# A change to a kernel

A Trainium2 kernel in raw Bass. Each change is traced through the code before it is run; then its result is given, and at the end why.

## The inputs

From the reference program:

~~~python
D_MODEL = 1024
BATCH = 1
SEQ = 512
DEPTH = 2
HEAD_DIM = 64
N_TOK_HEADS = 12
TOK_W = N_TOK_HEADS * HEAD_DIM
N_MEM_HEADS = 4
MEM_W = N_MEM_HEADS * HEAD_DIM
MIX_W = TOK_W + MEM_W
N_MEM = 256
Q_BLOCK = 128
DECAY_LORA = 64
AAA_LORA = 64
GATE_LORA = 128
RWKV_SHIFT_W = 3 * TOK_W + DECAY_LORA + AAA_LORA + GATE_LORA
RWKV_IN_W = RWKV_SHIFT_W + MEM_W
FOX_IN_W = 4 * TOK_W + N_TOK_HEADS + MEM_W
N_EXPERTS = 64
TOP_K = 6
D_EXPERT = 256
D_SHARED = 256
ROUTED_SCALE = 2.5
EXPERT_BLOCK = 128
N_FOX_LAYERS = (DEPTH + 1) // 2
N_RWKV_LAYERS = DEPTH // 2
DEEPNORM_ALPHA = (2 * DEPTH) ** 0.25
DEEPNORM_BETA = (8 * DEPTH) ** -0.25
LN_EPS = 1e-5
GN_EPS = 64e-5
kernel_name = 'hybrid_fox_rwkv7_memxattn_moe_deepnorm'
~~~

The reference program's inputs, by name, type and shape:

~~~text
x: float32 [1, 512, 1024]
mem: float32 [1, 256, 1024]
mem_ln_g: float32 [1024]
mem_ln_b: float32 [1024]
w_mem_kv: float32 [1024, 512]
fox_w_in: float32 [1, 1024, 3340]
fox_b_f: float32 [1, 12]
rwkv_w_in: float32 [1, 1024, 2816]
rwkv_mu: float32 [1, 2560]
rwkv_w0: float32 [1, 768]
rwkv_w2: float32 [1, 64, 768]
rwkv_a0: float32 [1, 768]
rwkv_a2: float32 [1, 64, 768]
rwkv_g2: float32 [1, 128, 768]
rwkv_k_k: float32 [1, 768]
rwkv_k_a: float32 [1, 768]
rwkv_r_k: float32 [1, 12, 64]
rwkv_lnx_g: float32 [1, 768]
rwkv_lnx_b: float32 [1, 768]
w_out: float32 [2, 1024, 1024]
ln1_g: float32 [2, 1024]
ln1_b: float32 [2, 1024]
w_router: float32 [2, 1024, 64]
router_bias: float32 [2, 64]
w_exp_gate: float32 [2, 64, 1024, 256]
w_exp_up: float32 [2, 64, 1024, 256]
w_exp_down: float32 [2, 64, 256, 1024]
w_sh_gate: float32 [2, 1024, 256]
w_sh_up: float32 [2, 1024, 256]
w_sh_down: float32 [2, 256, 1024]
ln2_g: float32 [2, 1024]
ln2_b: float32 [2, 1024]
~~~

## The kernel

This version passes the check below. Parts that the changes do not touch are left out, as marked.

~~~python
from contextlib import ExitStack
import numpy as np
import concourse.bass as bass
from concourse import mybir
F32, BF16, I32, U32 = mybir.dt.float32, mybir.dt.bfloat16, mybir.dt.int32, mybir.dt.uint32
ALU, ACT, AX = mybir.AluOpType, mybir.ActivationFunctionType, mybir.AxisListType
P = 128
D = 1024
T = 512
NT = T // P
KD = D // P
DEPTH = 2
HD = 64
NH = 12
# ... lines 15 to 19 left out
TOPK = 6
FE = 256
# ... lines 22 to 26 left out
PASS_STEPS = 2
BY_VECTOR = 2
BY_TENSOR = TOPK - BY_VECTOR
# ... lines 30 to 33 left out
ALPHA = (2 * DEPTH) ** 0.25
# ... lines 35 to 40 left out
class Chain:
    def __init__(self, eng, sem, start=0):
        self.eng, self.sem, self.n = eng, sem, start
    def inc(self, ins):
        ins.then_inc(self.sem, 1)
        self.n = self.n + 1
        return ins
    def __call__(self, ins):
        self.inc(ins)
        self.eng.wait_ge(self.sem, self.n)
class Phase(ExitStack):
    def __init__(self, nc):
        super().__init__()
        self.nc, self.sems = nc, []
    def sem(self, name):
        self.sems.append(self.nc.alloc_semaphore(name=name))
        return self.sems[-1]
# ... lines 58 to 65 left out
def constants(K, scope):
    nc = K.nc
    def sb(name, shape, dt=F32):
        return scope.enter_context(nc.sbuf_tensor(name, shape, dt))
    K.ident = sb("ident", [P, P])
    K.before = sb("before", [P, P], BF16)
    K.ident16 = sb("ident16", [P, P], BF16)
    K.causal = sb("causal", [P, P], BF16)
    K.upto = sb("upto_f32", [P, P])
    K.ones = sb("ones_f32", [P, P])
    K.heads = sb("heads", [P, P])
    K.masks4 = sb("masks4", [P, 4 * P], BF16)
    K.level = sb("level", [P, 7, P], BF16)
    K.blocks = sb("blocks", [P, P // BW, BW], BF16)
    K.ones16 = sb("ones16", [P, P], BF16)
    K.iota_e = sb("iota_e", [P, E])
    K.iota_s = sb("iota_s", [P, T])
    K.iota_j = sb("iota_j", [P, TOPK])
    K.levels = sb("levels", [P, EXTRA])
    K.rev_e = sb("rev_e", [P, E])
    K.rev_col = sb("rev_col", [P, 1])
    K.rank_at = sb("rank_at", [P, E])
    K.is_sorted = sb("is_sorted", [P, 1])
    K.fixed_rank = sb("fixed_rank", [P, 1])
    K.e_col16 = sb("e_col16", [P, 1], BF16)
    K.slot_cols = sb("slot_cols", [P, NT, PAIRS, 4], BF16)
    K.rank = sb("rank", [P, NT, E])
    K.gates = sb("gates", [P, NT, TOPK])
    K.plan_pair = sb("plan_pair", [1, MAX_PASSES + 4], I32)
    K.plan_level = sb("plan_level", [1, MAX_PASSES + 4], I32)
    K.plan_slot = sb("plan_slot", [1, MAX_PASSES + 4], I32)
    K.plan_end = sb("plan_end", [1, PAIRS], I32)
    K.plan_turns = sb("plan_turns", [1, 1], I32)
    K.plan_expert = sb("plan_expert", [1, E], I32)
    scratch = sb("iota_scratch", [P, T], I32)
    K.constants_made = scope.enter_context(nc.semaphore("constants_made"))
    def make(pool):
        step = Chain(pool, K.constants_made)
# ... lines 104 to 112 left out
        step.inc(pool.affine_select(out=K.ident[:], in_=K.ident[:], compare_op=ALU.not_equal, fill=1.0, base=0,
                                    pattern=[[-1, P]], channel_multiplier=1))
        K.ident_made = step.n
        step.inc(pool.affine_select(out=K.ident16[:], in_=K.ident16[:], compare_op=ALU.not_equal, fill=1.0, base=0,
                                    pattern=[[-1, P]], channel_multiplier=1))
        step.inc(pool.affine_select(out=K.causal[:], in_=K.causal[:], compare_op=ALU.is_ge, fill=-1e30, base=0,
                                    pattern=[[-1, P]], channel_multiplier=1))
        step.inc(pool.affine_select(out=K.upto[:], in_=K.upto[:], compare_op=ALU.is_ge, fill=0.0, base=0,
                                    pattern=[[1, P]], channel_multiplier=-1))
        step.inc(pool.affine_select(out=K.before[:], in_=K.before[:], compare_op=ALU.is_ge, fill=0.0, base=-1,
                                    pattern=[[1, P]], channel_multiplier=-1))
        for dst, pattern, base, mult in (
                (K.iota_s[:], [[1, T]], 0, 0), (K.iota_e[:], [[1, E]], 0, 0), (K.iota_j[:], [[1, TOPK]], 1, 0),
                (K.levels[:], [[SLOTS, EXTRA]], SLOTS, 0), (K.rev_e[:], [[-1, E]], E - 1, 0), (K.rev_col[:], [[0, 1]], E - 1, -1),
                (K.e_col16[:], [[0, 1]], 0, 1), (K.is_sorted[:], [[0, 1]], 0, 1), (K.rank_at[:, 0:FIXED], [[1, FIXED]], 2 * E, 0),
                (K.rank_at[:, FIXED:E], [[2, ROUNDS], [2 * ROUNDS, SORTED_PAIRS // ROUNDS], [1, 2]], 0, 0)):
# ... lines 129 to 155 left out
        K.all_made = step.n
    return make
class FirstPass:
    def __init__(self, K, L, scope):
        def sb(name, shape, dt):
            return scope.enter_context(K.nc.sbuf_tensor(f"first_{name}{L}", shape, dt, side="right"))
        def sem(name):
            return scope.enter_context(K.nc.semaphore(f"first_{name}{L}"))
        self.K = K
        self.x = sb("x", [P, D], F32)
        self.onehot = sb("onehot", [P, NT, 2, SLOTS], BF16)
        self.tok_f, self.tok, self.ahead = sb("tok_f", [P, 1], F32), sb("tok", [P, 1], I32), sb("ahead", [P, 3], I32)
        self.cleared, self.onehot_made, self.slots_made, self.tok_made, self.index_made, self.gathered = (
            sem(n) for n in ("cleared", "onehot_made", "slots_made", "tok_made", "index_made", "gathered"))
        self.slots = K.banks[6][:, 0:4]
    def one_hot(self, dve):
        K = self.K
# ... lines 173 to 182 left out
    def index_rows(self, dve):
        dve.wait_ge(self.slots_made, 1)
        dve.tensor_scalar(self.tok_f[:], self.slots[:, 0:1], float(NOBODY), self.slots[:, 1:2], ALU.add, ALU.add).then_inc(self.tok_made, 1)
        dve.wait_ge(self.tok_made, 1)
        dve.tensor_copy(self.tok[:], self.tok_f[:])
        for a in range(2):
            half = slice(64 * a, 64 * a + 64)
            last = dve.tensor_tensor(self.ahead[half, 0:1], self.slots[half, 2 + a:3 + a], self.tok_f[half, :], ALU.add)
        last.then_inc(self.index_made, 1)
    def gather(self, pool, L):
        K = self.K
# ... lines 194 to 196 left out
        pool.wait_ge(self.index_made, 1)
# ... lines 198 to 200 left out
class SharedExpert:
    def __init__(self, K, L):
        self.room, self.gate_room = ExitStack(), ExitStack()
        scope = self.room
        self.hidden = scope.enter_context(K.nc.sbuf_tensor(f"sh_h{L}", [P, 2, T], F32, side="right"))
        self.w = scope.enter_context(K.nc.sbuf_tensor(f"w_shd{L}", [P, 2, D], F32, side="right"))
        self.src = K.in_["w_sh_down"][L].rearrange("(j p) d -> p j d", p=P)
        self.first = FirstPass(K, L, self.room)
        self.gate = self.gate_room.enter_context(K.nc.sbuf_tensor(f"w_shg{L}", [P, KD * FE], F32, side="right"))
        self.gate_src = K.in_["w_sh_gate"][L].rearrange("(p k) f -> p (k f)", k=KD)
        self.loaded = scope.enter_context(K.nc.semaphore(f"w_shd{L}_loaded"))
        self.gate_loaded = scope.enter_context(K.nc.semaphore(f"w_shg{L}_loaded"))
    def load(self, eng):
        eng.dma_start(self.gate[:], self.gate_src).then_inc(self.gate_loaded, 16)
        eng.dma_start(self.w[:], self.src).then_inc(self.loaded, 16)
def routed_experts_tables(K, L, shared):
    nc, X, XT, ident = K.nc, K.X, K.XT, K.ident
    B = K.banks
    with Phase(nc) as scope:
        def sb(name, shape, dt=F32):
            return scope.enter_context(nc.sbuf_tensor(f"{name}{L}", shape, dt))
        def sem(name):
            return scope.sem(f"route{L}_{name}")
# ... lines 224 to 253 left out
        loaded, up_loaded = sem("loaded"), sem("up_loaded")
# ... lines 255 to 262 left out
        steps = sem("steps")
        with nc.Block() as block:
            @block.sync
            def _(sp):
                sp.dma_start(bias[:, 0, :], K.in_["router_bias"][L:L + 1, :].broadcast_to([P, E])).then_inc(loaded, 16)
# ... lines 268 to 277 left out
            def _(pe):
                def shared_products(gu, j):
# ... lines 280 to 282 left out
                    else:
                        pe.wait_ge(shared.gate_loaded, 16)
# ... lines 285 to 325 left out
            def _(dve):
                step = Chain(dve, steps)
                dve.wait_ge(loaded, 16)
# ... lines 329 to 336 left out
                dve.wait_ge(steps, step.n)
# ... lines 338 to 343 left out
                dve.wait_ge(steps, step.n)
                for t in range(NT):
                    step.inc(dve.tensor_tensor(hotw4[:, t], hot4[:, t], K.iota_j[:].unsqueeze(2).to_broadcast([P, TOPK, E]), ALU.mult))
                dve.wait_ge(steps, step.n)
# ... lines 348 to 361 left out
                step(dve.tensor_reduce(gsum[:, :, 0], K.gates[:], AX.X, ALU.add))
# ... lines 363 to 376 left out
                with nc.allow_low_precision(reason="multiples of 512 up to 2560 are exact in bfloat16"):
                    step.inc(dve.tensor_scalar(K.slot_cols[:, :, :, 2:4], at.rearrange("p t (i a) -> p t i a", a=2), float(T), -float(T), ALU.mult, ALU.add))
                dve.wait_ge(steps, step.n)
# ... lines 380 to 383 left out
                for t in range(NT):
                    step.inc(dve.scalar_tensor_tensor(K.rank[:, t, 0:E], B[5][:, t * E:(t + 1) * E], 1.0, mask[:, t, :], ALU.add, ALU.mult))
                dve.wait_ge(steps, step.n)
                step(dve.tensor_scalar_add(K.rank[:, :, 0:E], K.rank[:, :, 0:E], -1.0))
                shared.first.one_hot(dve)
                cnt = B[5][:, NT * E:(NT + 1) * E].rearrange("p (i a) -> p i a", a=2)
                step(dve.tensor_reduce(most[:, :, 0], cnt, AX.X, ALU.max))
                step(dve.tensor_tensor(over[:], most[:].to_broadcast([P, PAIRS, EXTRA]), K.levels[:].unsqueeze(1).to_broadcast([P, PAIRS, EXTRA]), ALU.is_gt))
                step(dve.tensor_reduce(n_extra[:], over[:], AX.X, ALU.add))
                step(dve.tensor_scalar_add(n_extra[:], n_extra[:], 1.0))
                step(dve.tensor_tensor_scan(end[:], n_extra[:], n_extra[:], 0.0, ALU.add, ALU.bypass))
                step(dve.tensor_scalar(turn[:], K.iota_s[:, 0:MAX_PASSES].rearrange("p (k u) -> p k u", u=2)[:, :, 0],
                                       end[:, PAIRS - 1:PAIRS], None, ALU.is_lt))
                step(dve.tensor_reduce(gsum[:, 0, :], turn[:], AX.X, ALU.add))
                step.inc(dve.tensor_copy(K.plan_turns[:], gsum[0:1, 0, :]))
                step(dve.scalar_tensor_tensor(gsum[:, 1, :], gsum[:, 0, :], 2.0, end[:, PAIRS - 1:PAIRS], ALU.mult, ALU.subtract))
                step(dve.tensor_scalar(end[:, 1:PAIRS], end[:, 1:PAIRS], gsum[:, 1, :], None, ALU.add))
# ... lines 401 to 403 left out
                step(dve.tensor_reduce(plan[:, 0:1], ended[:], AX.X, ALU.add))
                step(dve.tensor_reduce(evens[:], ended[:, 0:PAIRS - 1:2], AX.X, ALU.add))
                step(dve.scalar_tensor_tensor(plan[:, 1:2], evens[:], 2.0, plan[:, 0:1], ALU.mult, ALU.subtract))
                step(dve.tensor_tensor(ended[:], ended[:], end[:, 0:PAIRS - 1], ALU.mult))
                step(dve.tensor_reduce(plan[:, 2:3], ended[:], AX.X, ALU.max))
                step(dve.tensor_tensor(plan[:, 2:3], number, plan[:, 2:3], ALU.subtract))
                dve.tensor_scalar_min(plan[:, 2:3], plan[:, 2:3], float(EXTRA)).then_inc(planned, 1)
                shared.first.index_rows(dve)
# ... lines 412 to 416 left out
def load_expert(K, sp, L, e, slot, a, m):
# ... lines 418 to 420 left out
    sp.dma_start(K.W[:, slot, a, m, :], src).then_inc((K.w_gate, K.w_up, K.w_dn)[m][slot], 16)
def expert_loop(K, L, shared, out=None, next_weights=None):
    nc, B, ident = K.nc, K.banks, K.ident
    with Phase(nc) as scope:
        def sb(name, shape, dt=F32):
            return scope.enter_context(nc.sbuf_tensor(f"{name}{L}", shape, dt))
        def sem(name):
            return scope.sem(f"experts{L}_{name}")
        xt_room = K.XT[:].rearrange("p k t -> p (k t)")
        first = shared.first
        onehot = [first.onehot, sb("onehot1", [P, NT, 2, SLOTS], BF16)]
        tok_f = [first.tok_f, sb("tok_f1", [P, 1])]
        tok = [first.tok, sb("tok1", [P, 1], I32)]
        ahead = [sb("ahead0", [P, 3], I32), first.ahead]
        row = [sb(f"row{s}", [P, 1], I32) for s in range(2)]
        xg = [first.x[:], xt_room[:, D:2 * D]]
        xt = [xt_room[:, (2 + s) * D:(3 + s) * D].rearrange("p (k t) -> p k t", k=KD) for s in range(2)]
# ... lines 438 to 446 stand in the diff
        x_turned, xt_a, xt_d = sem("x_turned"), sem("xt_a"), sem("xt_d")
# ... lines 448 to 453 stand in the diff
            return eng.value_load(table[0:1, bass.ds(n, 1)] if not isinstance(n, int) else table[0:1, n:n + 1],
                                  min_val=0, max_val=most)
        def through(n, s):
            return 8 * (n - s) + 16
        def held(eng, value):
            return value if isinstance(value, int) else eng.to_reg(value)
# ... lines 460 to 473 left out
        def slot_rows(pe, s, n):
            pair = entry(pe, K.plan_pair, n, PAIRS - 1)
            wait_from(pe, index_made, n)
            pe.wait_ge(onehot_made, n + 1)
            for t in range(NT):
                last = pe.matmul(slots, onehot[s][:, t].rearrange("p a s -> p (a s)"),
# ... lines 480 to 482 left out
        def index_rows(dve, s, dst, n, step):
            dve.wait_ge(slots_made, n + 1)
            wait_from(dve, gathered[s], through(n - 2, s))
            step(dve.tensor_scalar(tok_f[s][:], slots[:, 0:1], float(NOBODY), slots[:, 1:2], ALU.add, ALU.add))
            dve.tensor_copy(tok[s][:], tok_f[s][:])
            for a in range(2):
                half = slice(64 * a, 64 * a + 64)
                last = dve.tensor_tensor(dst[half, :], slots[half, 2 + a:3 + a], tok_f[s][half, :], ALU.add)
            last.then_inc(index_made, 1)
        def gather(pool, s, n):
            value = held(pool, n + 1)
            pool.wait_ge(cleared, 1)
            pool.wait_ge(index_made, value)
# ... lines 496 to 498 left out
        def turn_x(pe, s, n):
            pe.wait_ge(gathered[s], through(n, s))
            xk = xg[s].rearrange("p (q k) -> p k q", k=KD)
            for k in range(KD):
                ins = pe.transpose(B[k // 4][:, (k % 4) * P:(k % 4 + 1) * P], xk[:, k, :], ident[:])
                if k % 4 == 3:
                    ins.then_inc(x_turned, 1)
        def keep_xt(eng, s, n, half):
            eng.wait_ge(x_turned, 2 * n + 1 + half)
            dst = xt_room[:, (2 + s) * D + half * 512:(2 + s) * D + half * 512 + 512]
            if half == 0:
                eng.activation(dst, B[0][:], ACT.Copy).then_inc(xt_a, 1)
            else:
                eng.tensor_copy(dst, B[1][:]).then_inc(xt_d, 1)
        def gate_up(pe, s, n, pair, w):
            pe.wait_ge(xt_a, n + 1)
            pe.wait_ge(xt_d, n + 1)
            wait_from(pe, hidden_done, n)
            for m, done in ((0, gate_done), (1, gate_up_done)):
                pe.wait_ge((K.w_gate, K.w_up)[m][w], pair * 16 + (K.w_base + 32 - 16 * w))
# ... lines 519 to 525 stand in the diff
            act.wait_ge(gate_done, n + 1)
            act.activation(sig[:], gate, ACT.Sigmoid).then_inc(sigmoid_done, 1)
        def hidden(dve, n, step):
            dve.wait_ge(sigmoid_done, n + 1)
            step(dve.tensor_tensor(gu[:], sig[:], gate, ALU.mult))
            dve.wait_ge(gate_up_done, n + 1)
            dve.tensor_tensor(h[:], gu[:], up, ALU.mult).then_inc(hidden_done, 1)
        def turn_h(pe, n):
            pe.wait_ge(hidden_done, n + 1)
            hk = h[:].rearrange("p (q j) -> p j q", j=2)
            for j in range(2):
                last = pe.transpose(B[3][:, j * P:(j + 1) * P], hk[:, j, :], ident[:])
            last.then_inc(h_turned, 1)
# ... lines 539 to 541 left out
        def down(pe, n, pair, w):
# ... lines 543 to 546 left out
            for half in range(2):
                for j in range(2):
                    for a in range(2):
                        at = j * D + half * 512
                        last = pe.matmul(B[5 + half][64 * a:64 * a + 64, :], ht[:, j, 64 * a:64 * a + 64],
                                         K.W[:, w, a, 2, at:at + 512], start=(j == 0), stop=(j == 1))
                last.then_inc(down_done, 1)
        def keep_y(eng, s, n, half):
            wait_from(eng, stored[s], through(n - 2, s))
            eng.wait_ge(down_done, 2 * n + 1 + half)
            dst = y[s][:, half * 512:half * 512 + 512]
            if half == 0:
                eng.activation(dst, B[5][:], ACT.Copy).then_inc(y_a, 1)
            else:
                eng.tensor_copy(dst, B[6][:]).then_inc(y_d, 1)
        def scatter(pool, s, n):
            value = held(pool, n + 1)
            pool.wait_ge(cleared, 1)
            pool.wait_ge(y_a, value)
            pool.wait_ge(y_d, value)
# ... lines 567 to 572 stand in the diff
                def refill(i, slot):
                    passes = sp.value_load(K.plan_end[0:1, bass.ds(i, 1)], min_val=1, max_val=MAX_PASSES)
                    experts = [sp.value_load(K.plan_expert[0:1, bass.ds(2 * i + 4 + a, 1)], min_val=0, max_val=E - 1) for a in range(2)]
                    used, used2 = held(sp, passes), held(sp, passes * 2)
                    sp.wait_ge(gate_done, 1)
                    sp.wait_ge(gate_done, used)
                    for a in range(2):
# ... lines 580 to 588 left out
                ending.load_early(sp)
# ... lines 590 to 592 left out
                ending.load(sp)
            @block.gpsimd
            def _(pool):
# ... lines 596 to 610 left out
                    pool.wait_ge(gathered[s], all_gathered)
                pool.memset(tok_f[0][:], 0.0).then_inc(ending.y_stored, 1)
            @block.tensor
            def _(pe):
                turn_x(pe, 0, 0)
                slot_rows(pe, 1, 1)
                def one_pass(n, u):
# ... lines 618 to 629 stand in the diff
                        from_slot(0)
                loop(pe, one_pass)
                ending.products(pe)
            @block.scalar
            def _(act):
                keep_xt(act, 0, 0, 0)
                def one_pass(n, u):
# ... lines 637 to 639 left out
                loop(act, one_pass)
                ending.scale(act)
            @block.vector
            def _(dve):
                step = Chain(dve, steps)
                one_hot(dve, 1, 1)
                keep_xt(dve, 0, 0, 1)
                index_rows(dve, 1, ahead[1][:, 1:2], 1, step)
                one_hot(dve, 0, 2)
                one_hot(dve, 1, 3)
                index_rows(dve, 0, ahead[1][:, 2:3], 2, step)
                start = step.n
# ... lines 652 to 659 stand in the diff
                    dve.tensor_copy(ahead[u][:, 0:2], ahead[1 - u][:, 1:3])
# ... lines 661 to 683 stand in the diff
        self.ln.load(sp)
        if self.next_weights is not None:
            self.next_weights.begin(sp)
    def load(self, sp):
        K, ln = self.K, self.ln
        sp.wait_ge(self.y_stored, 1)
        for t in range(NT):
            sp.dma_start(self.rows[:, t, BY_VECTOR:TOPK], self.y[t][:, BY_VECTOR:TOPK]).then_inc(self.loaded_t[t], 16)
            sp.dma_start(self.rows[:, t, 0:BY_VECTOR], self.y[t][:, 0:BY_VECTOR]).then_inc(self.loaded_v[t], 16)
        if self.out is not None:
            for t in range(NT):
                sp.wait_ge(ln.done, 2 * (t + 1))
# ... lines 696 to 722 stand in the diff
        if self.tiles is not None:
            self.tiles.turn(pe, self.ln, NT - 1)
    def sums(self, dve):
# ... lines 726 to 735 stand in the diff
            for half in range(2):
                dve.wait_ge(self.summed, 2 * t + half + 1)
                x = X[:, t, half * 512:(half + 1) * 512]
                step.inc(dve.tensor_tensor(x, x, B[2 * t + half][:], ALU.add))
            dve.wait_ge(self.added, step.n)
            self.ln.normalize(dve, X[:, t, :], t)
        if self.tiles is not None:
            self.tiles.copy_last(dve)
    def scale(self, act):
        K = self.K
        for t in range(NT):
            for j in range(BY_TENSOR):
                act.activation(self.diagonal[:, t, j, :], K.ident[:], ACT.Copy,
                               scale=K.gates[:, t, BY_VECTOR + j:BY_VECTOR + j + 1]).then_inc(self.diagonals, 1)
# ... lines 750 to 755 left out
class LayerNorm:
    def __init__(self, K, scope, name, g, b, room=None):
        nc = K.nc
        self.src = (g, b)
        if room is not None:
            self.g, self.b = room[:, 0:D], room[:, D:2 * D]
        else:
            self.g = scope.enter_context(nc.sbuf_tensor(f"{name}_g", [P, D], F32))
            self.b = scope.enter_context(nc.sbuf_tensor(f"{name}_b", [P, D], F32))
        self.stats = scope.enter_context(nc.sbuf_tensor(f"{name}_stats", [P, 2, 6], F32))
        four = scope.enter_context(nc.sbuf_tensor(f"{name}_mv", [P, 4], F32))
        self.mv, self.eps, self.rstd = four[:, 0:2], four[:, 2:3], four[:, 3:4]
        self.loaded = scope.sem(f"{name}_loaded")
        self.steps = scope.sem(f"{name}_steps")
        self.normal = scope.sem(f"{name}_normal")
        self.rooted = scope.sem(f"{name}_rooted")
        self.done = scope.sem(f"{name}_done")
    def load(self, eng):
        for dst, src in zip((self.g, self.b), self.src):
            eng.dma_start(dst[:], src.broadcast_to([P, D])).then_inc(self.loaded, 16)
    def normalize(self, dve, x, t):
        step = Chain(dve, self.steps, t * 3)
# ... lines 778 to 782 left out
        if t == 0:
            dve.wait_ge(self.loaded, 32)
# ... lines 785 to 789 left out
        dve.scalar_tensor_tensor(x, x, self.rstd, self.b[:], ALU.mult, ALU.add).then_inc(self.done, 2)
    def root(self, act, t):
        act.wait_ge(self.steps, 3 * t + 2)
        act.activation(self.rstd, self.mv[:, 1:2], ACT.Sqrt, bias=self.eps).then_inc(self.rooted, 1)
class TileTurner:
    def __init__(self, K, scope, name, banks):
        self.K, self.banks = K, banks
        self.turned = scope.sem(f"{name}_turned")
        self.by_act = scope.sem(f"{name}_by_act")
        self.by_dve = scope.sem(f"{name}_by_dve")
    def turn(self, pe, ln, t):
# ... lines 801 to 803 left out
        for half in range(2):
            bank = self.banks[2 * t + half]
            for q in range(4):
                last = pe.transpose(bank[:, q * P:(q + 1) * P], self.K.Xk[:, t, 4 * half + q, :], self.K.ident[:])
            last.then_inc(self.turned, 1)
    def parts(self, t, half):
        dst = self.K.XT[:, 4 * half:4 * half + 4, t * P:(t + 1) * P]
        return dst, self.banks[2 * t + half][:].rearrange("p (q t) -> p q t", q=4)
    def copy(self, act, t):
        for half in range(2 if t < NT - 1 else 1):
            act.wait_ge(self.turned, 2 * t + half + 1)
            act.activation(*self.parts(t, half), ACT.Copy).then_inc(self.by_act, 1)
# ... lines 816 to 822 left out
class Turner:
    def __init__(self, K, scope, name, src, dst, n_tiles, n_blocks=KD, n_banks=4):
        self.n_banks = n_banks
        self.K, self.dst, self.n_tiles, self.n_blocks, self.src = K, dst, n_tiles, n_blocks, src
        self.turned = scope.sem(f"{name}_turned")
        self.by_act = scope.sem(f"{name}_by_act")
        self.by_dve = scope.sem(f"{name}_by_dve")
# ... lines 830 to 843 left out
    def copy_even(self, act):
        for k in range(0, self.n_blocks, 2):
            act.wait_ge(self.turned, k + 1)
            act.activation(self.dst[:, k, :], self.K.banks[k % self.n_banks][:, 0:self.n_tiles * P], ACT.Copy).then_inc(self.by_act, 1)
    def copy_odd(self, dve):
        for k in range(1, self.n_blocks, 2):
            dve.wait_ge(self.turned, k + 1)
            dve.tensor_copy(self.dst[:, k, :], self.K.banks[k % self.n_banks][:, 0:self.n_tiles * P]).then_inc(self.by_dve, 1)
# ... lines 852 to 857 left out
def fox_layer(K, L, j, make_constants):
    nc, B, arena = K.nc, K.banks, K.arena
# ... lines 860 to 877 left out
    with Phase(nc) as scope:
        def sb(name, shape, dt=F32):
            return scope.enter_context(nc.sbuf_tensor(name, shape, dt))
        def sem(name):
            return scope.sem(f"foxin_{name}")
        NB = 4
# ... lines 884 to 893 left out
        loaded = [sem(f"loaded{s}") for s in range(NB)]
# ... lines 895 to 904 left out
        with nc.Block() as block:
            @block.sync
            def _(sp):
                for t in range(NT):
                    sp.dma_start(K.X[:, t, :], K.in_["x"][0, t * P:(t + 1) * P, :]).then_inc(x_loaded[t], 16)
                sp.dma_start(wf[:], w_in[:, :, 4 * TOKW:4 * TOKW + NH]).then_inc(loaded_f, 16)
                sp.dma_start(bf[:], K.in_["fox_b_f"][j].rearrange("(h a) -> h a", a=1)).then_inc(loaded_f, 16)
                for n, (kind, c) in enumerate(chunks):
# ... lines 913 to 922 left out
                    sp.dma_start(wc[n % NB][:], w_in[:, :, c0:c0 + WC]).then_inc(loaded[n % NB], 16)
# ... lines 924 to 933 left out
            def _(pe):
# ... lines 935 to 941 left out
                for n, (kind, c) in enumerate(chunks):
# ... lines 943 to 945 left out
                    else:
                        pe.wait_ge(loaded[n % NB], 16 * (n // NB + 1))
# ... lines 948 to 1038 left out
    with ExitStack() as scope:
        w_out = OutWeights(K, scope, L)
        attention(K, L, pairs, dict(qT=qT, kT=kT, v=v, sgT=sgT, qmT=qmT, probT=probT), w_out)
        shared = SharedExpert(K, L)
        output_projection(K, L, w_out, shared)
    return shared
class BlockSolver:
    def __init__(self, K, sems, name, heads):
        self.K, self.heads, self.name = K, heads, name
        self.rows = (heads.stop - heads.start) * NT * BLOCKS
        self.stored, self.loaded, self.steps, self.solved = (
            sems.sem(f"solver_{x}{name}") for x in ("stored", "loaded", "steps", "solved"))
    def take_room(self, scope):
        def sb(n, size):
            return scope.enter_context(self.K.nc.sbuf_tensor(f"solver_{n}{self.name}", [self.rows, size], F32, side="right"))
        n, self.w_flat, self.term = sb("n", BW * BW), sb("w", BW * BW), sb("t", BW * BW // 4)
        self.n, self.w = (x[:].rearrange("q (r k) -> q r k", r=BW) for x in (n, self.w_flat))
    def load(self, sp):
        sp.wait_ge(self.stored, 16 * BLOCKS)
        sp.dma_start(self.n, self.K.blocks_in[self.heads].rearrange("h c b r k -> (h c b) r k")).then_inc(self.loaded, 16)
# ... lines 1059 to 1063 left out
    def solve(self, eng):
        step = Chain(eng, self.steps)
# ... lines 1066 to 1068 left out
        eng.wait_ge(self.loaded, 16)
# ... lines 1070 to 1079 left out
class Bases:
    def __init__(self, K, R, sems):
        self.K, self.R = K, R
        self.loaded = [sems.sem(f"base_loaded{c}") for c in range(NT)]
        self.turned, self.made = sems.sem("base_turned"), sems.sem("base_made")
    def load(self, sp):
        sp.wait_ge(self.K.solved_stored, 16 * NH)
        for c in range(NT):
            sp.dma_start(self.K.XT[:, 0:GROUPS, c * P:(c + 1) * P],
                         self.K.blocks_out[c].rearrange("b r h k -> (b r) (h k)").rearrange("p (g x) -> p g x", g=GROUPS)).then_inc(self.loaded[c], 16)
    def turn(self, dve, c):
        dve.wait_ge(self.loaded[c], 16)
# ... lines 1092 to 1100 left out
def attention(K, L, pairs, d, w_out, solvers=None, bases=None, first_chunk=None):
    nc, B = K.nc, K.banks
    with Phase(nc) as scope:
        def sb(nm, shape, dt=F32):
            return scope.enter_context(nc.sbuf_tensor(f"att{L}_{nm}", shape, dt))
        def sem(nm):
            return scope.sem(f"att{L}_{nm}")
# ... lines 1108 to 1118 left out
        steps = sem("steps")
# ... lines 1120 to 1124 left out
        with nc.Block() as block:
# ... lines 1126 to 1142 left out
            def _(pe):
# ... lines 1144 to 1164 left out
                def weigh(j, b):
# ... lines 1166 to 1172 left out
                    for e in range(2):
                        h = 2 * i + e
                        last = pe.matmul(B[6 + j % 2][HD * e:HD * e + HD, q0:T], val[:, b, h * HD:(h + 1) * HD],
                                         probT[j % 2][:, e, b, q0:T], start=(b == 0), stop=(b == pair_blocks(j) - 1),
                                         skip_group_check=True)
# ... lines 1178 to 1262 left out
class OutWeights:
    def __init__(self, K, scope, L):
        self.src = K.in_["w_out"][L].rearrange("(k p) n -> p k n", p=P)
        self.tile = scope.enter_context(K.nc.sbuf_tensor(f"w_out{L}", [P, KD, D], F32))
        self.loaded = scope.enter_context(K.nc.semaphore(f"w_out{L}_loaded"))
    def load(self, eng):
        eng.dma_start(self.tile[:], self.src).then_inc(self.loaded, 16)
    def part(self, k, n):
        return self.tile[:, k, n * 512:(n + 1) * 512]
class LateOutWeights:
    ORDER = (6, 7, 0, 1, 2, 3, 4, 5)
    BANKS = (0, 1, 2, 7, 5, 6, 3, 4)
    def __init__(self, K, scope, L, first_six, last_two):
        self.K = K
        self.src = K.in_["w_out"][L].rearrange("(k p) n -> p k n", p=P)
        self.first_six, self.last_two = first_six, last_two
        self.loaded = {k: scope.enter_context(K.nc.semaphore(f"w_out{L}_rows{k}_loaded")) for k in (6, 0, 2, 4)}
    def load_two(self, eng, k):
        room, at = (self.last_two, k - 6) if k >= 6 else (self.first_six, k)
        eng.dma_start(room[:, at:at + 2, :], self.src[:, k:k + 2, :]).then_inc(self.loaded[k], 16)
# ... lines 1283 to 1285 left out
    def await_two(self, pe, k):
        pe.wait_ge(self.loaded[k], 16)
# ... lines 1288 to 1290 left out
def output_projection(K, L, w_out, shared, tiles_ready=0):
    nc, B, X = K.nc, K.banks, K.X
    with Phase(nc) as scope:
# ... lines 1294 to 1297 left out
        made, added = (scope.sem(f"outp{L}_{n}") for n in ("made", "added"))
        with nc.Block() as block:
            @block.sync
            def _(sp):
# ... lines 1302 to 1304 left out
                for t in range(NT):
                    sp.wait_ge(ln.done, 2 * t + 2)
                    sp.dma_start(K.x_rows[t * P:(t + 1) * P, :], X[:, t, :]).then_inc(K.x_stored, 16)
            @block.tensor
            def _(pe):
# ... lines 1310 to 1316 left out
                if tiles_ready:
# ... lines 1318 to 1324 left out
                    pe.wait_ge(added, 3)
                else:
                    pe.wait_ge(w_out.loaded, 16)
                    for t in range(NT):
                        for n in range(2):
                            i = 2 * t + n
                            if i >= 4:
                                pe.wait_ge(added, i - 3)
# ... lines 1333 to 1351 left out
            def _(dve):
                for t in range(NT):
                    for n in range(2):
# ... lines 1355 to 1359 left out
                        dve.scalar_tensor_tensor(xs, xs, ALPHA, bank[:], ALU.mult, ALU.add).then_inc(added, 1)
                    dve.wait_ge(added, 2 * t + 2)
# ... lines 1362 to 1370 left out
def rwkv_layer(K, L, j, finish_last):
    nc, B, arena = K.nc, K.banks, K.arena
# ... lines 1373 to 1390 left out
    R.W = carve(P, (2 * NH, P), rk_at + NH * P)
# ... lines 1392 to 1397 left out
    with ExitStack() as outer:
        def sbo(name, shape, dt=F32):
            return outer.enter_context(nc.sbuf_tensor(f"rwkv_{name}", shape, dt))
# ... lines 1401 to 1406 left out
        with Phase(nc) as scope:
            def sb(name, shape, dt=F32):
                return scope.enter_context(nc.sbuf_tensor(f"rwkv_{name}", shape, dt))
# ... lines 1410 to 1426 left out
    shared = SharedExpert(K, L)
# ... lines 1428 to 1430 left out
class RwkvWeights:
    def __init__(self, K, scope, R, j, g2):
        def sb(name, shape):
            return scope.enter_context(K.nc.sbuf_tensor(f"rin_{name}", shape, F32))
        self.I, self.R, self.j, self.g2 = K.in_, R, j, g2
        self.src = K.in_["rwkv_w_in"][j].rearrange("(p k) n -> p k n", k=KD)
        self.tiles = [sb(f"w{s}", [P, KD, P]) for s in range(WBUFS)]
        self.rows = sb("rows", [N_VEC, P])
        self.loaded = [scope.sem(f"rin_loaded{s}") for s in range(WBUFS)]
        self.small = scope.sem("rin_small")
    def load(self, sp, n):
        col = WC * IN_ORDER[n // 2] + P * (n % 2)
        sp.dma_start(self.tiles[n % WBUFS][:], self.src[:, :, col:col + P]).then_inc(self.loaded[n % WBUFS], 16)
    def begin(self, sp):
        I, j = self.I, self.j
# ... lines 1446 to 1456 left out
def rwkv_inputs(K, R, j, weights, qmT, solvers):
    nc, B = K.nc, K.banks
    with Phase(nc) as scope:
        def sb(name, shape, dt=F32):
            return scope.enter_context(nc.sbuf_tensor(f"rin_{name}", shape, dt))
        def sem(name):
            return scope.sem(f"rin_{name}")
        wc, loaded, small = weights.tiles, weights.loaded, weights.small
# ... lines 1465 to 1476 left out
        made, copied, mixed, steps, vec_t, vec_k, zeroed, bent, gated = (
            sem(n) for n in ("made", "copied", "mixed", "steps", "vec_t", "vec_k", "zeroed", "bent", "gated"))
# ... lines 1479 to 1497 left out
        with nc.Block() as block:
# ... lines 1499 to 1513 left out
            def _(pe):
# ... lines 1515 to 1541 left out
                def diagonal(i):
# ... lines 1543 to 1550 left out
                    for c in range(NT):
                        for e in range(2):
                            half = slice(HD * e, HD * e + HD)
# ... lines 1554 to 1563 left out
                for i in range(n_tiles):
                    pe.wait_ge(loaded[i % WBUFS], 16 * (i // WBUFS + 1))
# ... lines 1566 to 1606 left out
            def _(act):
# ... lines 1608 to 1617 left out
                def gate(_):
# ... lines 1619 to 1665 left out
            def _(dve):
                step = Chain(dve, steps)
                def mix(i):
# ... lines 1669 to 1675 left out
                    dve.scalar_tensor_tensor(dst, dst, R.vec[:, MU + seq[i]:MU + seq[i] + 1], hi[:, 1:T + 1], ALU.mult, ALU.add).then_inc(mixed, 1)
# ... lines 1677 to 1679 left out
                def sums(i):
# ... lines 1681 to 1687 left out
                    dve.wait_ge(steps, step.n)
# ... lines 1689 to 1692 left out
                    dve.tensor_tensor(fa[s][:], fa[s][:], middle[:, 1:NT], ALU.add).then_inc(scanned, 1)
# ... lines 1694 to 1731 left out
def rwkv_chunks(K, R, j, g2, bases, attend, w_out):
    nc, B = K.nc, K.banks
    with Phase(nc) as scope:
        def sb(name, shape, dt=F32):
            return scope.enter_context(nc.sbuf_tensor(f"rck_{name}", shape, dt))
        def sem(name):
            return scope.sem(f"rck_{name}")
        W = [R.W[:, s * NH:(s + 1) * NH, :] for s in range(2)]
        Tm, Xm, QT5, QT6 = R.Tm, R.Xm, R.QT5, R.QT6
        A = sb("A", [P, NH, 3 * P])
        loaded, base_made = sem("loaded"), bases.made
# ... lines 1743 to 1752 left out
        spread, scaled, diag_made, bonus_made, summed, gate_made, outs = (
            sem(n) for n in ("spread", "scaled", "diag_made", "bonus_made", "summed", "gate_made", "outs"))
# ... lines 1755 to 1860 left out
        S = [sb(f"S{s}", [P, TILES, HD]) for s in range(2)]
# ... lines 1862 to 1870 left out
        with nc.Block() as block:
            @block.sync
            def _(sp):
                sp.dma_start(scale_of[:], K.in_["rwkv_lnx_g"][j:j + 1, :].broadcast_to([NH, TOKW]).rearrange("h (i d) -> h i d", i=TILES)).then_inc(loaded, 16)
                sp.dma_start(offset_rows[:], K.in_["rwkv_lnx_b"][j].rearrange("(i d) -> i d", i=TILES)).then_inc(loaded, 16)
# ... lines 1876 to 1881 left out
            def _(pool):
# ... lines 1883 to 1902 left out
                pool.wait_ge(loaded, 32)
# ... lines 1904 to 1914 left out
            def _(pe):
# ... lines 1916 to 2018 left out
                def bonus(c):
                    pe.wait_ge(diag_made, c + 1)
                    pe.wait_ge(scaled, 2 * c + 2)
# ... lines 2022 to 2026 left out
                def gate(c):
                    pe.wait_ge(summed, 2 * c + 2)
# ... lines 2029 to 2041 left out
                pe.wait_ge(loaded, 32)
# ... lines 2043 to 2095 left out
            def _(act):
# ... lines 2097 to 2108 left out
                def keep_deviations(c):
                    wait_from(act, scaled, 2 * c)
# ... lines 2111 to 2220 left out
def shared_state(nc, scope, ins):
    def sb(name, shape, dt=F32):
        return scope.enter_context(nc.sbuf_tensor(name, shape, dt))
    def sem(name):
        return scope.enter_context(nc.semaphore(name))
    K = Names()
    K.nc, K.in_ = nc, ins
    K.banks = [scope.enter_context(nc.psum_tensor(f"bank{i}", [P, 512], F32)) for i in range(8)]
    K.X = sb("X", [P, NT, D])
    K.XT = sb("XT", [P, KD, T])
    K.Xk = K.X[:].rearrange("p t (q k) -> p t k q", k=KD)
    K.W = sb("W", [P, 2, 2, 3, KD * FE])
    K.arena = K.W[:].rearrange("p a b c d -> p (a b c d)")
    K.k_memT = sb("k_memT", [HD, NMH, NMEM])
    K.v_mem = sb("v_mem", [P, NMEM // P, MEMW])
    K.x_rows = nc.dram_tensor("x_rows", [T, D], F32).ap()
    K.y_rows = nc.dram_tensor("y_rows", [TOPK * T, D], F32).ap()
    K.blocks_in = nc.dram_tensor("blocks_in", [NH, NT, BLOCKS, BW, BW], F32).ap()
    K.blocks_out = nc.dram_tensor("blocks_out", [NT, BLOCKS, BW, NH, BW], F32).ap()
    K.solved_stored = sem("solved_stored")
    K.w_gate = [sem("w_gate0"), sem("w_gate1")]
    K.w_up = [sem("w_up0"), sem("w_up1")]
    K.w_dn = [sem("w_dn0"), sem("w_dn1")]
    K.x_stored, K.out_stored = sem("x_stored"), sem("out_stored")
    return K
def decoder_trunk(nc, ins, out):
    with ExitStack() as scope:
        K = shared_state(nc, scope, ins)
        make_constants = constants(K, scope)
        for L in range(DEPTH):
            if L % 2 == 0:
                shared = fox_layer(K, L, L // 2, make_constants)
            else:
                shared = rwkv_layer(K, L, L // 2, lambda weights: expert_loop(K, L - 1, shared, None, weights))
# ... lines 2255 to 2277 left out
~~~

## The check

Each version is built for the chip and then run in the instruction-level simulator with its race detector on. The run must end, and the outputs must be finite and agree with the reference within bounds. A version can fail by a data race, a semaphore race, a deadlock, NaN or inf, wrong values, a read of memory that it has not written, or a refusal by the build. The simulator fills memory that was never written with NaN and refuses most reads of bytes that still belong to an earlier tile.

## Change 1, to the kernel above

~~~diff
--- before.py
+++ after.py
@@ -438,9 +438,9 @@
         y = [xt_room[:, 0:D], sb("y1", [P, D])[:]]
         sig, gu, h = sb("sig", [P, FE]), sb("gu", [P, FE]), sb("h", [P, FE])
         ht = sb("ht", [P, 2, P])
-        ending = Combination(K, L, scope, shared, out, next_weights)
+        ending = Combination(K, L, scope, out, next_weights)
         slots = B[4][:, 0:4]
-        gate, up = B[2][:, 0:FE], B[7][:, 0:FE]
+        gate, up = B[2][:, 0:FE], B[2][:, FE:2 * FE]
         cleared = sem("cleared")
         onehot_made, slots_made, index_made = first.onehot_made, first.slots_made, first.index_made
         gathered = [first.gathered, sem("gathered1")]
@@ -448,6 +448,7 @@
         gate_done, gate_up_done, sigmoid_done, hidden_done = sem("gate_done"), sem("gate_up_done"), sem("sigmoid_done"), sem("hidden_done")
         h_turned, ht_kept, down_done = sem("h_turned"), sem("ht_kept"), sem("down_done")
         y_a, y_d = sem("y_a"), sem("y_d")
+        shared_made, shared_added = sem("shared_made"), sem("shared_added")
         stored = [sem("stored0"), sem("stored1")]
         steps = sem("steps")
         def entry(eng, table, n, most):
@@ -519,7 +520,8 @@
                 for k in range(KD):
                     for a in range(2):
                         last = pe.matmul((gate, up)[m][64 * a:64 * a + 64, :], xt[s][:, k, 64 * a:64 * a + 64],
-                                         K.W[:, w, a, m, k * FE:(k + 1) * FE], start=(k == 0), stop=(k == KD - 1))
+                                         K.W[:, w, a, m, k * FE:(k + 1) * FE], start=(k == 0), stop=(k == KD - 1),
+                                         skip_group_check=True)
                 last.then_inc(done, 1)
         def sigmoid(act, n):
             wait_from(act, hidden_done, n)
@@ -567,6 +569,23 @@
             pool.indirect_dma_start(out=K.y_rows, out_offset=bass.IndirectOffsetOnAxis(ap=row[s][:], axis=0),
                                     in_=y[s], in_offset=None,
                                     bounds_check=TOPK * T - 1, oob_is_err=False).then_inc(stored[s], 16)
+        def shared_product(pe, piece):
+            t, half = divmod(piece, 2)
+            if piece == 0:
+                pe.wait_ge(shared.loaded, 16)
+            else:
+                pe.wait_ge(shared_added, piece)
+            for j in range(2):
+                last = pe.matmul(B[7][:], shared.hidden[:, j, t * P:(t + 1) * P], shared.w[:, j, half * 512:(half + 1) * 512],
+                                 start=(j == 0), stop=(j == 1))
+            last.then_inc(shared_made, 1)
+        def add_shared(dve, piece):
+            t, half = divmod(piece, 2)
+            dve.wait_ge(shared_made, piece + 1)
+            x = K.X[:, t, half * 512:(half + 1) * 512]
+            dve.scalar_tensor_tensor(x, x, ALPHA, B[7][:], ALU.mult, ALU.add).then_inc(shared_added, 1)
+        def early(n):
+            return isinstance(n, int)
         with nc.Block() as block:
             @block.sync
             def _(sp):
@@ -618,12 +637,20 @@
                     pair, slot = entry(pe, K.plan_pair, n, PAIRS - 1), entry(pe, K.plan_slot, n, 1)
                     def from_slot(w):
                         gate_up(pe, u, n, pair, w)
-                        if isinstance(n, int) and n == 0:
+                        if early(n) and n == 0:
                             slot_rows(pe, 0, 2)
+                        if early(n):
+                            shared_product(pe, 4 * n)
                         turn_x(pe, 1 - u, n + 1)
+                        if early(n):
+                            shared_product(pe, 4 * n + 1)
                         turn_h(pe, n)
+                        if early(n):
+                            shared_product(pe, 4 * n + 2)
                         slot_rows(pe, 1 - u, n + 3)
                         down(pe, n, pair, w)
+                        if early(n):
+                            shared_product(pe, 4 * n + 3)
                     with pe.If(slot > 0):
                         from_slot(1)
                     with pe.Else():
@@ -652,8 +679,14 @@
                 def one_pass(n, u):
                     step = Chain(dve, steps, start + n * PASS_STEPS)
                     hidden(dve, n, step)
+                    if early(n):
+                        add_shared(dve, 4 * n)
                     keep_xt(dve, 1 - u, n + 1, 1)
+                    if early(n):
+                        add_shared(dve, 4 * n + 1)
                     keep_ht(dve, n)
+                    if early(n):
+                        add_shared(dve, 4 * n + 2)
                     wait_from(dve, stored[u], through(n - 2, u))
                     dve.wait_ge(index_made, n + 3)
                     dve.tensor_copy(row[u][:], ahead[1 - u][:, 0:1])
@@ -661,23 +694,25 @@
                     index_rows(dve, 1 - u, ahead[u][:, 2:3], n + 3, step)
                     one_hot(dve, u, n + 4)
                     keep_y(dve, u, n, 1)
+                    if early(n):
+                        add_shared(dve, 4 * n + 3)
                 loop(dve, one_pass)
                 ending.sums(dve)
     shared.room.close()
 class Combination:
-    def __init__(self, K, L, scope, shared, out, next_weights):
+    def __init__(self, K, L, scope, out, next_weights):
         def sb(name, shape):
             return scope.enter_context(K.nc.sbuf_tensor(f"{name}{L}", shape, F32))
         def sem(name):
             return scope.sem(f"combine{L}_{name}")
-        self.K, self.shared, self.out, self.next_weights = K, shared, out, next_weights
+        self.K, self.out, self.next_weights = K, out, next_weights
         self.rows = K.arena.rearrange("p (t j d) -> p t j d", t=NT, j=TOPK)
         self.y = K.y_rows.rearrange("(j t p) d -> t p j d", j=TOPK, p=P)
         self.diagonal = sb("diagonal", [P, NT, BY_TENSOR, P])
         self.loaded_v = [sem(f"rows_v{t}") for t in range(NT)]
         self.loaded_t = [sem(f"rows_t{t}") for t in range(NT)]
-        self.added, self.diagonals, self.summed, self.scaled, self.y_stored = (
-            sem(n) for n in ("added", "diagonals", "summed", "scaled", "y_stored"))
+        self.added, self.diagonals, self.summed, self.y_stored = (
+            sem(n) for n in ("added", "diagonals", "summed", "y_stored"))
         self.ln = LayerNorm(K, scope, f"ln2_{L}", K.in_["ln2_g"][L:L + 1, :], K.in_["ln2_b"][L:L + 1, :])
         self.tiles = TileTurner(K, scope, f"combine_tiles{L}", K.banks) if out is None else None
     def load_early(self, sp):
@@ -696,27 +731,15 @@
                 sp.dma_start(self.out[0, t * P:(t + 1) * P, :], K.X[:, t, :]).then_inc(K.out_stored, 16)
             sp.wait_ge(K.out_stored, 16 * NT)
     def products(self, pe):
-        B, shared = self.K.banks, self.shared
-        pe.wait_ge(self.scaled, 1)
-        pe.wait_ge(self.diagonals, 1)
-        pe.wait_ge(shared.loaded, 16)
-        def shared_product(t):
-            for half in range(2):
-                for j in range(2):
-                    pe.matmul(B[2 * t + half][:], shared.hidden[:, j, t * P:(t + 1) * P], shared.w[:, j, half * 512:(half + 1) * 512],
-                              start=(j == 0), stop=False)
-        for t in range(NT - 1):
-            shared_product(t)
-        pe.wait_ge(self.diagonals, NT * BY_TENSOR)
+        B = self.K.banks
         for t in range(NT):
-            if t == 1:
-                shared_product(NT - 1)
+            pe.wait_ge(self.diagonals, (t + 1) * BY_TENSOR)
             pe.wait_ge(self.loaded_t[t], 16)
             for half in range(2):
                 for j in range(BY_TENSOR):
                     last = pe.matmul(B[2 * t + half][:], self.diagonal[:, t, j, :],
                                      self.rows[:, t, BY_VECTOR + j, half * 512:(half + 1) * 512],
-                                     start=False, stop=(j == BY_TENSOR - 1))
+                                     start=(j == 0), stop=(j == BY_TENSOR - 1))
                 last.then_inc(self.summed, 1)
             if self.tiles is not None and t:
                 self.tiles.turn(pe, self.ln, t - 1)
@@ -726,10 +749,7 @@
         K, X, B = self.K, self.K.X, self.K.banks
         step = Chain(dve, self.added)
         for t in range(NT):
-            dve.tensor_scalar_mul(X[:, t, :], X[:, t, :], ALPHA).then_inc(self.scaled, 1)
-        for t in range(NT):
             dve.wait_ge(self.loaded_v[t], 16)
-            dve.wait_ge(self.scaled, t + 1)
             for j in range(BY_VECTOR):
                 step(dve.scalar_tensor_tensor(X[:, t, :], self.rows[:, t, j, :], K.gates[:, t, j:j + 1], X[:, t, :],
                                               ALU.mult, ALU.add))
~~~

### Trace

1. The diff, hunk by hunk.
- Hunk 1: `Combination` loses the `shared` argument. `up` moves from `B[7][:, 0:FE]` to `B[2][:, FE:2 * FE]`, beside `gate` in bank 2.
- Hunk 2: two new semaphores, `shared_made` and `shared_added`.
- Hunk 3: the `gate_up` matmuls get `skip_group_check=True`.
- Hunk 4: new `shared_product` (PE, writes all of `B[7]`), `add_shared` (DVE, `X = ALPHA*X + B[7]`) and `early`.
- Hunk 5: PE runs pieces 4n..4n+3 inside passes where `n` is a Python int.
- Hunks 6 and 7: DVE runs `add_shared` for the same pieces. `Combination` drops `shared` and `scaled`.
- Hunk 8: `products` drops the shared products and the waits on `scaled`, `diagonals >= 1` and `shared.loaded`. It waits on `diagonals` per tile and starts each group with `start=(j == 0)`.
- Hunk 9: `sums` drops the `ALPHA` scaling and the `scaled` waits.

2. Bank 2 geometry. FE = 256 fp32 values take 1024 bytes. `gate` is bytes 0..1023 and `up` is bytes 1024..2047 of each partition's 2 KiB bank. The two halves `a = 0, 1` cover partitions 0..63 and 64..127, so both names lie on all four quadrants of bank 2. The shapes fit.

3. Do the written-bits of the two groups interfere? The loop is `for m ... for k ... for a`, so all 16 gate matmuls are issued before the first `up` matmul. The Trainium skill, "TensorE: Matmul & The Clock Gate", states that matmuls start and end in program order. The `start=True` of `up` clears the bits of the whole bank on its quadrants, but the data stay, and the gate group is already complete. The `up` group then accumulates over k = 1..7 on its own columns. The values are sound in this respect.

4. Who touches bank 2 in pass n = 0, and when?
- PE, m = 0: 16 matmuls into `gate`, then `last.then_inc(done, 1)` brings `gate_done` to 1.
- PE, m = 1: one wait, `pe.wait_ge((K.w_gate, K.w_up)[m][w], ...)`, which is a weight DMA semaphore. Then 16 matmuls into `up`, and `gate_up_done` becomes 1.
- ACT: `act.wait_ge(gate_done, n + 1)`, then `act.activation(sig[:], gate, ACT.Sigmoid)` reads bank 2.
- DVE: `dve.wait_ge(sigmoid_done, n + 1)`, then `dve.tensor_tensor(gu[:], sig[:], gate, ALU.mult)` reads bank 2. The wait `dve.wait_ge(gate_up_done, n + 1)` comes only after that read.

5. Does anything keep the sigmoid's read apart from the `up` writes? `sigmoid` waits on `hidden_done >= n` and `gate_done >= n + 1`, and neither is raised by an `up` matmul of this pass. PE does not wait on `sigmoid_done` between m = 0 and m = 1. At `gate_done = 1`, ACT is released to read columns 0..255 exactly as PE begins 16 matmuls into columns 256..511 of the same bank and quadrants.

The Trainium skill, "PSUM — Partial Sum Buffer", states that two engines on one bank and quadrant at once collide even on disjoint columns. The hardware does not arbitrate, and the reader mostly gets wrong data. With `up` in bank 7, the early release on `gate_done` was safe. Now both the ACT read and the first DVE read are unordered against the PE writes. `skip_group_check=True` adds no semaphore. The missing order holds on every pass, the first at n = 0 of layer 0.

6. Bank 2 across passes. `gate_up` of pass n + 1 has `wait_from(pe, hidden_done, n + 1)`, and `hidden_done` is raised by the DVE read of `up`. That read follows the `step` on the `gate` read, which follows `sigmoid_done`. The next pass's writes are ordered after all readers.

7. Bank 7 handshake. Piece 0: PE waits `shared.loaded >= 16`, runs two matmuls, and `shared_made` becomes 1. DVE waits for 1, reads `B[7]`, and `shared_added` becomes 1. Piece p waits `shared_added >= p`, so piece 3 waits for 3 and piece 7 for 7. Each overwrite of `B[7]` follows the previous read. Each semaphore has one incrementing engine. The pieces appear in both `If` arms, only one of which runs, so the counts match.

8. Can the new waits form a cycle? In pass 0 the PE order is gate_up, slot_rows, piece 0, turn_x(1), piece 1, turn_h, piece 2, slot_rows(3), down, piece 3. The DVE order is hidden, add 0, keep_xt(1), add 1, keep_ht, add 2, index_rows(3), keep_y, add 3.
- Add 0 needs piece 0, which needs only the load.
- Piece 1 needs add 0, which follows `hidden` and so `gate_up`.
- keep_xt needs turn_x, issued before piece 1.
- Piece 2 needs add 1, whose inputs are piece 1 and keep_xt.
- keep_ht needs turn_h, issued before piece 2.
- Piece 3 needs add 2, and add 3 follows keep_y, which needs `down`.
- Piece 4 in pass 1 needs add 3, which depends on nothing from pass 1.

Every printed wait points backwards. The waits inside `keep_ht` and `down`, and most lines of `one_hot`, are left out.

9. Coverage. NT × 2 = 8 pieces are needed, so exactly n = 0 and n = 1 must arrive as ints. Piece 7 gives t = 3, half = 1, and `X[:, 3, 512:1024]` is in range. The body of `loop` is left out, so the number of int passes is not confirmed here. Each half of X is scaled by `ALPHA` once, as the removed `tensor_scalar_mul` did.

10. Operands and earlier writers. `add_shared` has one SBUF input and one PSUM input, which is legal on VectorE. The matmul output is 512 fp32 columns, one bank. `shared.hidden` is written in the routing phase before this block, and `shared.w` is covered by `shared.loaded`. The store of X to `x_rows` was issued in `output_projection`, and the line that waits on `x_stored` is left out.

11. Removed waits in the ending. `sums` now reads X with no DVE wait on `shared_added`. PE's wait for 7 covers adds up to piece 6 through later semaphores. Piece 7 is followed by many DVE instructions but by no printed wait on the value 8, so `X[:, 3, 512:1024]` may be a second unordered pair, met much later.

The dropped `scaled >= 1` kept PE off the banks until DVE left the loop. It is now replaced by `loaded_t[t]`, which follows `y_stored`, the last scatters and so `y_a` and `y_d`. `diagonals >= (t + 1) * 4` gives 4, 8, 12, 16 and matches `scale`. With `start=(j == 0)` each group is self-contained.

12. Weighing. No build refusal or deadlock follows from the printed lines. The bank 7 handshake is closed by `shared_added`. The conflict of step 5 has no ordering on any schedule and is reached in pass 0 of the first expert loop, ahead of the possible same-engine pair of step 11 and ahead of any output comparison. The forecast is a PSUM bank conflict on bank 2, between the `up` matmuls and the sigmoid's read of `gate`.

Verdict before the run: it fails with a data race (chance of passing: 10 in 100).

### Result

The version failed with a data race.

~~~text
PsumBankConflict: PSUM bank conflict (core 0): Activation READ(bank2) and the earlier PE WRITE(bank2) both use PSUM bank 2, partitions 0-31, and nothing orders them: the earlier instruction is PE instruction #899 and engine Activation is only synchronized with PE instructions through #890.
Prior Instruction I-3346 :  PE Matmult out=[dt.float32@bank2_set+256:[[512, 64], [1, 256]]] in=[dt.float32@W_set+3072:[[24576, 128], [1, 256]], dt.float32@XT_set+2560:[[4096, 128], [1, 64]]] start_tensor_calc=False stop_tensor_calc=False tile_size=(128, 64) tile_position=(0, 0) 
Current Instruction I-4353 : ACT Activation wait:S[experts0_gate_done]>=1 out=[dt.float32@sig0_set:[[256, 128], [1, 256]]] in=[dt.float32@bank2_set:[[512, 128], [1, 256]], 0, 1, 0] func=ActivationFunctionType.Sigmoid  update:S[experts0_sigmoid_done]++1
~~~

## Trying a fix

Step 5 found this: PE #899 writes `up` at `bank2_set+256`, while the sigmoid waits only for `experts0_gate_done` >= 1, which orders PE through #890. The repair makes `sigmoid` wait for `gate_up_done`; this also covers the DVE read of `gate` behind `sigmoid_done`.

~~~diff
--- before.py
+++ after.py
@@ -526,5 +526,5 @@
         def sigmoid(act, n):
             wait_from(act, hidden_done, n)
-            act.wait_ge(gate_done, n + 1)
+            act.wait_ge(gate_up_done, n + 1)
             act.activation(sig[:], gate, ACT.Sigmoid).then_inc(sigmoid_done, 1)
         def hidden(dve, n, step):
~~~

Both bank 2 groups are complete before ACT reads, DVE follows through `sigmoid_done`, and PE writes again only after `hidden_done`. The `up` matmuls never wait for the sigmoid, so no cycle arises. The `gate_done` increments remain for `refill`. Later waits on DVE's own steps, the `added` chain among them, should also cover piece 7 before `sums` reads tile 3. The remaining risk is the left-out `loop`, which likely peels exactly two passes. Chance of passing: 87 in 100.

The patched version passed the check.

The run confirms that the one changed wait is enough for this check; the patched version was not run on a chip. It cures the fault and gives up the overlap of the sigmoid with the `up` matmuls of its pass. PE could instead wait, before `m = 1`, for both reads of `gate`, if `slot_rows(pe, 0, 2)` also moved ahead of that wait: DVE's `index_rows` for it comes before `hidden`, so without the move pass 0 would deadlock. The forecast's "never wait for the sigmoid" holds within a pass only: `wait_from(pe, hidden_done, n)` puts later passes behind it. Its remark on `loop` guesses at left-out lines.

## Why change 1 failed

The Trainium skill, "PSUM — Partial Sum Buffer", gives the deciding rule: two engines on one bank and quadrant at once collide even on disjoint columns. A chip would be harmed too where the two accesses overlap in time: by that page the run then ends with status 1004 and the reader mostly gets wrong data (not run). The kernel before the change had the same early release, protected by `up` lying in bank 7.

The trace in hindsight. Step 5 decided it, and the run of the patched version bears it out.

Steps 8 and 9 rested partly on left-out lines (`keep_ht`, `down`, `one_hot`, `loop`), and step 10 on the left-out wait on `x_stored`. The patched version keeps `early`, `shared_product` and `add_shared` as the change wrote them and agrees with the reference, which supports step 9's coverage and shows no cycle in the new waits.

Step 11's possible second pair, piece 7 against `sums`, gets no wait for `shared_added` at 8 in the patched version, and the simulator did not report it. Before `sums` reaches tile 3, DVE has waited through `step` on its own later instructions for tiles 0 to 2, which step 11 did not count.

To carry over. When a change packs two PSUM tiles into one bank, check that each access is ordered, one way or the other, against every access by another engine to that bank and quadrant, not only those to its own columns. A semaphore raised between two matmul groups releases the reader while the second group may still write, unless PE waits for the read before it starts that group.
